# A change to a kernel

A Trainium2 kernel in Tile. Each change is traced through the code before it is run; then its result is given, and at the end why.

## The inputs

From the reference program:

~~~python
D_MODEL = 1024
BATCH = 1
SEQ = 1024
DEPTH = 1
CHUNK = 64
D_MIX = D_MODEL
HEAD_DIM = 64
GROUP_W = D_MIX // 4
A_GROUPS = GROUP_W // HEAD_DIM
A_BLOCK = 128
B_HEADS = GROUP_W // HEAD_DIM
B_PREV_CHUNKS = 8
B_BAND = (B_PREV_CHUNKS + 1) * CHUNK
REL_CLIP = 128
C_HEADS = GROUP_W // HEAD_DIM
IDX_HEADS = 8
IDX_DIM = 64
TOPK_MAX = 256
Q_BLOCK = 128
T5_BUCKETS = 32
T5_MAX_DIST = 128
N_MEM = 256
M_HEADS = GROUP_W // HEAD_DIM
DEEPNORM_ALPHA = (2 * DEPTH) ** 0.25
DEEPNORM_BETA = (8 * DEPTH) ** -0.25
LN_EPS = 1e-5
SPLITS = (GROUP_W, GROUP_W, GROUP_W,
          GROUP_W, GROUP_W, GROUP_W, GROUP_W,
          GROUP_W, GROUP_W, GROUP_W, GROUP_W,
          IDX_HEADS * IDX_DIM, IDX_DIM, IDX_HEADS,
          GROUP_W, GROUP_W)
D_IN = sum(SPLITS)
kernel_name = "hybrid_streaming_gmlp_band_dsa_mem"
_first_inputs = setup_inputs
_narrow_inputs = setup_inputs
~~~

The reference program's inputs, by name, type and shape:

~~~text
x: float32 [1, 1024, 1024]
mem: float32 [1, 256, 1024]
ln_in_g: float32 [1024]
ln_in_b: float32 [1024]
w_in: float32 [1, 1024, 3912]
b_in: float32 [1, 3912]
a_ln_g: float32 [1, 256]
a_ln_b: float32 [1, 256]
a_ws: float32 [1, 4, 128, 128]
a_bs: float32 [1, 4, 128]
b_rel: float32 [1, 4, 257]
t5_table: float32 [32, 4]
w_mem_kv: float32 [1, 1024, 512]
w_out: float32 [1, 1024, 1024]
b_out: float32 [1, 1024]
ln_g: float32 [1, 1024]
ln_b: float32 [1, 1024]
~~~

## The kernel

This version passes the check below. Parts that the changes do not touch are left out, as marked.

~~~python
import math
from contextlib import ExitStack
import numpy as np
import concourse.bass as bass
import concourse.tile as tile
from concourse import mybir
from concourse.masks import make_identity
from concourse._compat import with_exitstack
F32 = mybir.dt.float32
F32R = mybir.dt.float32r
F16 = mybir.dt.float16
BF16 = mybir.dt.bfloat16
U16 = mybir.dt.uint16
F8 = mybir.dt.int8
U32 = mybir.dt.uint32
AF = mybir.ActivationFunctionType
ALU = mybir.AluOpType
AX = mybir.AxisListType
PSUM = bass.MemoryType.PSUM
DRAM = bass.MemoryType.DRAM
P = 128
NB = 8
KT = 8
SEQ = 1024
DM = 1024
EPS = 1e-5
ALPHA = 2.0 ** 0.25
NEG = -1e30
LOW = -2e38
PSHIFT = 14.0 * math.log(2.0)
TOPK = 256
C0_FIRST, LATE = (0, 1, 6, 7, 5), "17 16 15 14 04 13 03 12 02 11 10"
HR = 2
BOOST_Q = 2000
WH = (0, 0)
MHB = 2
LAG_O = 14
OB, LB = 400, 0
LG_AT = 0
PRELOAD = (6,)
FIRST_LOADS = "xgmxmwxwx"
ML_V = (6,)
HR_V = 6
LB_V = (7, 6)
HR_S4 = 3
WO_V = 0
LAG, LAG_T, LAG_S, LAG_C = 22, 15, 4, 6
INDEX_ORDER, EARLY = "h0 q2 h1 q3 h2 h3", "a0 a1 m0 m1"
B0_ORDER, B1_ORDER, C0_PROJ = "g0 v1 g1 k0 k1", "q0 q1 k0 k1 v0 g0 v1 g1", "k0 k1 q0 q1 v0 g0 v1 g1"
RATES = (48, 64, 64, 64)
PRI = 10 ** 6
PACE = ((10,), (8,), (9,), (10,), (15,))
MASKS = (6, 7, 5), (4, 3, 2)
C1_STEPS = 40
C1_ORDER, C1_HELD, HELD_PARTS, HELD_STEPS = "k0 k1 v1 q1 v0 g1", "q0 g0", 5, 16
OUT_FROM, OUT_PER = 3, 1
S4, EV, WB, SB, BOOST = 8, 4, 5, 4, 400
TB = 4
INDEX_GROUPS = (2, 3), (4,), (5,), (6,), (7,)
BANKS = {"pp": 2, "qk": 2, "pt": 3, "pv": 1}
A_U, A_V, A_G, B_Q, B_K, B_V, B_G = 0, 256, 512, 768, 1024, 1280, 1536
C_Q, C_K, C_V, C_G, I_Q, I_K, I_W, M_Q, M_G = 1792, 2048, 2304, 2560, 2816, 3328, 3392, 3400, 3656
def f32(ap):
    return ap.bitcast(F32)
@with_exitstack
def tile_trunk(ctx, tc, x, mem, ln_in_g, ln_in_b, w_in, b_in, a_ln_g, a_ln_b, a_ws, a_bs,
               b_rel_rev, t5_table, w_mem, w_out, b_out, ln_g, ln_b, bucket1h, out):
    nc = tc.nc
    G, SP = nc.gpsimd, nc.sync
    class Engine:
        def __init__(self, engine):
            self.engine, self.after, self.last = engine, None, None
        def __getattr__(self, name):
            op = getattr(self.engine, name)
            def run(*a, **k):
                ins = op(*a, **k)
                self.last = ins.ins
                if self.after is not None:
                    tc.add_manual_dep(ins.ins, self.after.name, mybir.DependencyInfo(
                        mybir.DependencyClass.NoSync, mybir.DependencyReason.DATA), reason="filler")
                return ins
            return run
    PE, V, S = Engine(nc.tensor), Engine(nc.vector), Engine(nc.scalar)
    def run(steps):
        while True:
            try:
                next(steps)
            except StopIteration as e:
                return e.value
    cp = ctx.enter_context(tc.tile_pool(name="cp", bufs=1))
    gp = ctx.enter_context(tc.tile_pool(name="gp", bufs=1))
    ps = ctx.enter_context(tc.tile_pool(name="ps", bufs=1, space=PSUM))
    dp = ctx.enter_context(tc.tile_pool(name="dp", bufs=1, space=DRAM))
    ident = cp.tile([P, P], F32, name="ident")
    make_identity(nc, ident)
    mhalf = cp.tile([P, 1], F32, name="mhalf")
    V.memset(mhalf, -0.5)
    shift1 = cp.tile([P, 1], F32, name="shift1")
    V.memset(shift1, PSHIFT)
    one = cp.tile([P, 1], BF16, name="one")
    S.activation(one, mhalf, AF.Copy, scale=-2.0)
    def bcast(t, vec):
        n = vec.shape[-1]
        SP.dma_start(out=t, in_=bass.AP(tensor=vec.tensor, offset=vec.offset, ap=[[0, P], [1, n]]))
    def rstd_of(var, tmp):
        G.tensor_scalar(tmp, var, EPS, 0.0, ALU.add, ALU.add)
        G.tensor_tensor(tmp, tmp, mhalf, ALU.pow)
    col = {}
    bias = cp.tile([P, 31], F32, name="bias")
    hbias = cp.tile([P, 31], F32, name="hbias")
    spans = ((0, 26, P), (I_K, 1, 72), (M_Q, 4, P))
    for c0, n, _ in spans:
        for t in range(n):
            col[c0 + t * P] = len(col)
    def load_biases():
        V.memset(hbias, 0.0)
        for c0, n, m in spans:
            a = col[c0]
            SP.dma_start(out=bias[:m, a:a + n], in_=b_in[c0:c0 + n * m].rearrange("(t p) -> p t", p=m))
            V.tensor_scalar(hbias[:m, a:a + n], bias[:m, a:a + n], 0.5, None, ALU.mult)
    h_dram = [dp.tile([P, DM], F32, name=f"h_dram{r}") for r in range(NB)]
    gate_dram = [[dp.tile([P, 512], F32, name=f"gate{k}_{i}") for i in range(2)] for k in range(KT)]
    mix_dram = [dp.tile([P, KT, P], F32, name=f"mix{r}") for r in range(NB)]
    rows_dram = {g: dp.tile([4, 384], F32, name=f"rows_dram{g}") for g in "BC"}
    near_dram = {g: dp.tile([P, 4, 384], F32, name=f"near_dram{g}") for g in "BC"}
    hT = [[gp.tile([P, KT, 512], F32R, tag="big", bufs=4, name=f"hT{part}{i}") for part in "hl"] for i in range(2)]
    def hh(k, a, b):
        return hT[a // 512][0][:, k, a % 512:a % 512 + b - a]
    def hl(k, a, b):
        return hT[a // 512][1][:, k, a % 512:a % 512 + b - a]
    def s4(name, dt=F32R, shape=(P, SEQ)):
        return gp.tile(list(shape), dt, tag="s4", bufs=S4, name=name)
    def small(shape, name, bufs=3):
        return gp.tile(list(shape), F32, tag=name, bufs=bufs, name=name)
    def lane(base):
        was = tc.cur_priority
        tc.cur_priority = base
        return was
    ep = ctx.enter_context(ExitStack())
    E = ep.enter_context(tc.tile_pool(name="ep", bufs=1))
    def ev(name, bufs=EV):
        return E.tile([P, 512], F32, tag="ev", bufs=bufs, name=name)
    def bank(tag, name=None):
        return ps.tile([P, 512], F32, tag=tag, bufs=BANKS[tag], name=name or tag)
    loads = []
    def wblock(w, c0, m=P):
        raw = E.tile([P, KT, P], F32, tag="raw", bufs=2, name="raw")
        loads.append(SP.dma_start(out=raw[:, :, :m], in_=w[:, c0:c0 + m].rearrange("(k p) c -> p k c", p=P)).ins)
        ts = []
        if m < P:
            narrow = [gp.tile([P, 2, KT // 2, m], F32R, tag=tag, bufs=1, name="wnar") for tag in ("planes", "score6")]
        for q in range(2):
            t = E.tile([P, 2, 4, P], F32R, tag="w", bufs=WB, name="wblk") if m == P else narrow[q]
            r = raw[:, 4 * q:4 * q + 4, :m]
            if WH[0] <= len(loads) < WH[1]:
                G.tensor_scalar(t[:, 0], r, 1.0, 0.0, ALU.mult, ALU.add)
            else:
                S.activation(t[:, 0], r, AF.Copy)
            G.tensor_sub(t[:, 1], r, f32(t[:, 0]))
            ts.append(t)
        return ts
    def project(t, a, b, m=P, hi=hh, lo=hl, tag="pp"):
        acc = bank(tag, "acc")
        for k in range(KT):
            wh, wl = t[k // 4][:, 0, k % 4, :m], t[k // 4][:, 1, k % 4, :m]
            PE.matmul(acc[:m, :b - a], wh, hi(k, a, b), start=(k == 0), stop=False)
            PE.matmul(acc[:m, :b - a], wh, lo(k, a, b), start=False, stop=False)
            PE.matmul(acc[:m, :b - a], wl, hi(k, a, b), start=False, stop=(k == KT - 1))
            yield
        return acc
    HALVES = ((0, 512), (512, 1024))
    def silu_of(acc, bcol):
        hb = hbias[:, bcol:bcol + 1]
        xh, t = ev("xh"), ev("t")
        S.activation(xh, acc, AF.Identity, bias=hb, scale=0.5)
        S.activation(t, acc, AF.Tanh, bias=hb, scale=0.5)
        V.scalar_tensor_tensor(t, t, 1.0, xh, ALU.add, ALU.mult)
        return t
    def gelu_of(acc, bcol):
        xh, t = ev("xh"), ev("t")
        S.activation(xh, acc, AF.Identity, bias=hbias[:, bcol:bcol + 1], scale=0.5)
        S.activation(t, xh, AF.Square)
        G.tensor_scalar(t, t, 4 * 0.044715, 1.0, ALU.mult, ALU.add)
        G.tensor_mul(t, t, xh)
        S.activation(t, t, AF.Tanh, scale=2.0 * math.sqrt(2.0 / math.pi))
        V.scalar_tensor_tensor(t, t, 1.0, xh, ALU.add, ALU.mult)
        return t
    def v_parts(vT, dst, nblk, tag="pp"):
        pt = bank(tag, "vt")
        for j in range(nblk):
            PE.transpose(pt[:, j * P:(j + 1) * P], vT[:, j * P:(j + 1) * P], ident)
        src = pt[:, :nblk * P].rearrange("p (r h d) -> p r h d", r=nblk, h=2)
        res = ev("vr")
        rest = res[:, :nblk * P].rearrange("p (r h d) -> p r h d", r=nblk, h=2)
        S.activation(dst[:, :, :, 0, :], src, AF.Copy)
        V.tensor_sub(rest, src, dst[:, :, :, 0, :])
        S.activation(dst[:, :, :, 1, :], rest, AF.Copy)
        G.tensor_sub(dst[:, :, :, 2, :], rest, dst[:, :, :, 1, :])
    def two_heads(q, k, pieces):
        last = None
        for accs, c, n, qs, ks in pieces:
            for t, (x, y) in enumerate(((q[0], k[0]), (q[1], k[0]), (q[0], k[1]))):
                for odd in range(2):
                    rows = slice(64 * odd, 64 * odd + 64)
                    ins = PE.matmul(accs[odd][:, c:c + n], x[rows, qs:qs + P], y[rows, ks:ks + n],
                                    start=(t == 0), stop=(t == 2))
                    if last is not None:
                        tc.add_manual_dep(ins.ins, last.name, mybir.DependencyInfo(
                            mybir.DependencyClass.NoSync, mybir.DependencyReason.DATA), reason="in turn")
                    last = ins.ins
    def two_banks():
        return bank("qk"), bank("pt", "qk")
    def pieces_of(n):
        return {640: ((0, 384), (384, 640)), 768: ((0, 384), (384, 768)), 896: ((0, 384), (384, 896)),
                1024: ((0, 512), (512, 1024))}.get(n, ((0, n),))
    g_in = s4("g_in", F32)
    b_col = cp.tile([P, KT], F32, name="b_col")
    mT = [s4(f"mT{i}", F32R, (P, 4, 256)) for i in range(4)]
    def x_load(rb):
        tag = ("S", "S", "S", "S", "s4", "score7", "v3", "v3")[rb]
        xt = gp.tile([P, DM], F32, tag=tag, bufs={"S": SB, "v3": 2, "s4": S4}.get(tag, 1), name="xt")
        SP.dma_start(out=xt, in_=x[rb * P:(rb + 1) * P, :])
        return xt
    def x_rows(rb, xt):
        st = E.tile([P, 2, 6], F32, tag="st", bufs=2, name="st")
        V.bn_stats(st[:, 0], xt[:, :512])
        V.bn_stats(st[:, 1], xt[:, 512:])
        mv = E.tile([P, 2], F32, tag="mv", bufs=2, name="mv")
        V.bn_aggr(mv, st)
        rs = E.tile([P, 1], F32, tag="rs", bufs=2, name="rs")
        with tc.high_priority(offset=BOOST):
            rstd_of(mv[:, 1:2], rs)
        V.scalar_tensor_tensor(xt, xt, mv[:, 0:1], g_in, ALU.subtract, ALU.mult)
        with tc.high_priority(offset=BOOST):
            S.activation(xt, xt, AF.Copy, scale=rs)
    def x_parts(half, xts):
        high, rest = hT[half]
        for k in range(KT):
            pt = bank(("pt", "qk")[k % 2], "xT")
            for j in range(4):
                PE.transpose(pt[:, j * P:(j + 1) * P], xts[j][:, k * P:(k + 1) * P], ident)
            begin = S.activation(high[:, k, :], pt, AF.Identity, bias=b_col[:, k:k + 1])
            end = V.scalar_tensor_tensor(rest[:, k, :], pt, b_col[:, k:k + 1], f32(high[:, k, :]), ALU.add, ALU.subtract)
        return end.ins, begin.ins
    def mem_load(r):
        mt = s4("mt", F32)
        SP.dma_start(out=mt, in_=mem[r * P:(r + 1) * P, :])
        return mt
    def mem_parts(r, mt):
        for q in range(2):
            pt = bank("pt")
            for j in range(4):
                k = 4 * q + j
                PE.transpose(pt[:, j * P:(j + 1) * P], mt[:, k * P:(k + 1) * P], ident)
            src, dst = pt.rearrange("p (a b) -> p a b", a=4), slice(r * P, (r + 1) * P)
            S.activation(mT[q][:, :, dst], src, AF.Copy)
            V.tensor_sub(mT[2 + q][:, :, dst], src, f32(mT[q][:, :, dst]))
    def mhi(k, a, b):
        return mT[k // 4][:, k % 4, a:b]
    def mlo(k, a, b):
        return mT[2 + k // 4][:, k % 4, a:b]
    def gate_half(t, c0, kt, i, tag="pp"):
        acc = yield from project(t, *HALVES[i], tag=tag)
        with tc.high_priority(offset=BOOST):
            g = silu_of(acc, col[c0])
        SP.dma_start(out=gate_dram[kt][i], in_=g)
    def parts_half(t, c0, parts, a, b, boost=BOOST):
        hi, lo = parts
        acc = yield from project(t, a, b)
        n, bc = b - a, bias[:, col[c0]:col[c0] + 1]
        with tc.high_priority(offset=boost):
            S.activation(hi[:, a:b], acc[:, :n], AF.Identity, bias=bc)
            V.scalar_tensor_tensor(lo[:, a:b], acc[:, :n], bc, f32(hi[:, a:b]), ALU.add, ALU.subtract)
    farB = cp.tile([P, 384], BF16, name="farB")
    V.memset(farB, 0.0)
    V.memset(farB[64:128, 0:64], NEG)
    xts, mts, w_kv = [], [], []
    for what in FIRST_LOADS:
        if what == "x":
            xts.append(x_load(len(xts)))
        if what == "m":
            mts.append(mem_load(len(mts)))
        if what == "w":
            w_kv.append(wblock(w_mem, len(w_kv) * P))
        if what == "g":
            bcast(g_in, ln_in_g)
    SP.dma_start(out=b_col, in_=ln_in_b.rearrange("(t p) -> p t", p=P))
    load_biases()
    for r in range(2):
        mem_parts(r, mts[r])
    for rb in range(4):
        x_rows(rb, xts[rb])
    def kv_of_mem(i):
        t = ev("kv")
        for pair in range(2):
            acc = run(project(w_kv[2 * i + pair], 0, 256, P, mhi, mlo))
            S.activation(t[:, pair * 256:pair * 256 + 256], acc[:, :256], AF.Copy)
            if not i:
                w_kv.append(wblock(w_mem, 256 + pair * P))
        return t
    km = kv_of_mem(0)
    first_half = x_parts(0, xts)
    vm = kv_of_mem(1)
    wik = wblock(w_in, I_K, 72)
    wmg = wblock(w_in, M_G)
    ikh = s4("ikh")
    ikl = s4("ikl")
    iwT = s4("iwT", F32)
    def ik_half(a, b):
        acc = run(project(wik, a, b, 72))
        bk = col[I_K]
        with tc.high_priority(offset=BOOST):
            for lo in (0, 64):
                S.activation(ikh[lo:lo + 64, a:b], acc[0:64, :], AF.Identity, bias=bias[0:64, bk:bk + 1])
            S.activation(iwT[64:72, a:b], acc[64:72, :], AF.Identity, bias=bias[64:72, bk:bk + 1])
            for lo in (0, 64):
                V.scalar_tensor_tensor(ikl[lo:lo + 64, a:b], acc[0:64, :], bias[0:64, bk:bk + 1],
                                       f32(ikh[0:64, a:b]), ALU.add, ALU.subtract)
    with tc.issue_after(loads[3]):
        xts += [x_load(rb) for rb in range(4, NB)]
    ik_half(0, 512)
    with tc.issue_after(first_half[0]):
        for rb in range(4, NB):
            x_rows(rb, xts[rb])
    run(gate_half(wmg, M_G, 6, 0, "pv"))
    second_half = x_parts(1, xts[4:])
    v3m_t = s4("v3m", BF16, (P, 2048))
    v3m = [v3m_t[:, 768 * i:768 * i + 768].rearrange("p (r h t d) -> p r h t d", r=2, h=2, t=3) for i in range(2)]
    for pair in range(2):
        v_parts(vm[:, pair * 256:pair * 256 + 256], v3m[pair], 2)
    ik_half(512, 1024)
    run(gate_half(wmg, M_G, 6, 1, "pv"))
    iw = cp.tile([P, NB, 8], F32, name="iw")
    km_t = s4("km", F32R, (P, 2, 2, 256))
    kmem = [(km_t[:, 0, i, :], km_t[:, 1, i, :]) for i in range(2)]
    with tc.issue_after(second_half[0]), tc.issue_after(second_half[1]):
        S.activation(km_t[:, 0], km.rearrange("p (i n) -> p i n", i=2), AF.Copy)
        V.tensor_sub(km_t[:, 1], km.rearrange("p (i n) -> p i n", i=2), f32(km_t[:, 0]))
    def near_table(g, t):
        SP.dma_start(out=rows_dram[g], in_=t)
        SP.dma_start(out=near_dram[g], in_=rows_dram[g].unsqueeze(0).to_broadcast([P, 4, 384]))
    def table_loads():
        rev, oh = ev("rev")[:4, :257], ev("oh")[:32, :384]
        tab = E.tile([32, 4], F32, name="tab")
        SP.dma_start(out=rev, in_=b_rel_rev)
        SP.dma_start(out=oh, in_=bucket1h)
        SP.dma_start(out=tab, in_=t5_table)
        return rev, oh, tab
    def tables(rev, oh, tab):
        nbt = ev("nbt")[:4, :384]
        V.memset(nbt, 0.0)
        V.tensor_scalar(nbt[:, 127:383], rev[:, 0:256], rev[:, 0:1], 8.0, ALU.subtract, ALU.mult)
        near_table("B", nbt)
        ptc = bank("pv", "oh")
        PE.matmul(ptc[:4, :384], tab, oh, start=True, stop=True)
        nct = ev("nct")[:4, :384]
        V.tensor_copy(nct, ptc[:4, :384])
        near_table("C", nct)
    RBS = list(range(2, NB))
    score = {rb: gp.tile([P, (rb + 1) * P], F32, name=f"score{rb}", tag=f"score{rb}") for rb in RBS}
    def iq_tile(j):
        t = wblock(w_in, I_Q + j * P)
        q = [s4("iqh"), s4("iql")]
        for a, b in ((256, 512), (512, 1024)):
            run(parts_half(t, I_Q + j * P, q, a, b, BOOST_Q))
        return q
    def index_heads(j, q):
        for rbs in INDEX_GROUPS:
            rs = {rb: [gp.tile([P, 1024], F32, tag="S", bufs=SB, name="relu") for _ in range(2)] for rb in rbs}
            pieces = [(rb, a, b, two_banks()) for rb in rbs for a, b in pieces_of((rb + 1) * P)]
            two_heads(q, (ikh, ikl), [(accs, 0, b - a, rb * P, a) for rb, a, b, accs in pieces])
            for rb, a, b, accs in pieces:
                for odd in range(2):
                    S.activation(rs[rb][odd][:, a:b], accs[odd][:, :b - a], AF.Relu, scale=0.125)
            for rb in rbs:
                n = (rb + 1) * P
                for odd in range(2):
                    h = 2 * j + odd
                    r = rs[rb][odd]
                    if h == 0:
                        V.tensor_scalar(score[rb], r[:, :n], iw[:, rb, h:h + 1], None, ALU.mult)
                    else:
                        V.scalar_tensor_tensor(score[rb], r[:, :n], iw[:, rb, h:h + 1], score[rb], ALU.mult, ALU.add)
    def gelu_half(t, c0, i):
        acc = yield from project(t, *HALVES[i])
        with tc.high_priority(offset=BOOST):
            return gelu_of(acc, col[c0])
    def gate_of_a(p):
        wu, wg = wblock(w_in, A_U + p * P), wblock(w_in, A_G + p * P)
        for i in range(2):
            u = yield from gelu_half(wu, A_U + p * P, i)
            acc = yield from project(wg, *HALVES[i], tag="pv")
            with tc.high_priority(offset=BOOST):
                g = silu_of(acc, col[A_G + p * P])
                G.tensor_mul(u, u, g)
            SP.dma_start(out=gate_dram[p][i], in_=u)
    table_parts = table_loads()
    iqs = [iq_tile(0)]
    with tc.issue_after(loads[-1]):
        for rb in range(NB):
            SP.dma_start(out=h_dram[rb], in_=xts[rb])
    tables(*table_parts)
    iqs.append(iq_tile(1))
    ptw = bank("pv", "iwt")
    for rb in range(NB):
        PE.transpose(ptw[:, rb * 8:rb * 8 + 8], iwT[64:72, rb * P:(rb + 1) * P], ident[64:72, 64:72])
    S.activation(iw, ptw[:, :64].rearrange("p (a b) -> p a b", a=NB), AF.Copy, scale=8.0 ** -0.5)
    wg7 = []
    def gates_of(order):
        for what, j in order.split():
            if what == "a":
                yield from gate_of_a(int(j))
            if what == "m":
                wg7.append(wg7[0] if wg7 else wblock(w_in, M_G + P))
                yield from gate_half(wg7[0], M_G + P, 7, int(j))
    for what, j in INDEX_ORDER.split():
        j = int(j)
        if what == "q":
            iqs.append(iq_tile(j))
        if what == "h":
            index_heads(j, iqs[j])
        run(gates_of(f"{what}{j}"))
        if what == "h" and j == 3:
            for rb in RBS:
                V.memset(score[rb][0:64, (rb + 1) * P - 64:(rb + 1) * P], LOW)
    def spread(pt, n):
        t = gp.tile([P, 10, P], F16, tag="pT", bufs=TB, name="pT")
        ph, pl = [t[:, a:a + 4].rearrange("p j q -> p (j q)") for a in (0, 4)]
        S.activation(ph[:, :n], pt[:, :n], AF.Copy)
        V.tensor_sub(pl[:, :n], pt[:, :n], ph[:, :n])
        return [ph[:, j * P:(j + 1) * P] for j in range(n // P)], [pl[:, j * P:(j + 1) * P] for j in range(n // P)]
    def turned(sc, n):
        row, nb = sc.bitcast(F16), n // P
        both = 4 * n <= 2048
        high, rest = row[:, 2 * n:3 * n], row[:, 3 * n:4 * n] if both else row[:, :n]
        G.tensor_scalar(high, sc[:, :n], 1.0, 0.0, ALU.mult, ALU.add)
        G.tensor_sub(rest, sc[:, :n], high)
        t = gp.tile([P, 10, P], F16, tag="pT", bufs=TB, name="pT")
        if both:
            SP.dma_start_transpose(out=t[:, :2 * nb, :], in_=row[:, 2 * n:4 * n])
        else:
            SP.dma_start_transpose(out=t[:, :nb, :], in_=high)
            SP.dma_start_transpose(out=t[:, nb:2 * nb, :], in_=rest)
        return [t[:, j] for j in range(nb)], [t[:, nb + j] for j in range(nb)]
    def pv_mm(pv, j, ph, pl, v3, first, last):
        PE.matmul(pv[:, j * 192:j * 192 + 192], ph, v3.rearrange("p t d -> p (t d)"),
                  start=first, stop=False)
        PE.matmul(pv[:, j * 192:j * 192 + 128], pl, v3[:, 0:2].rearrange("p t d -> p (t d)"),
                  start=False, stop=last)
    done = []
    def normalized(pv, rsum, kt):
        ri = small([P, 2], "ri")
        V.reciprocal(ri, rsum)
        o = small([P, 2, 64], "o", 2)
        done.append(V.tensor_reduce(o, pv[:, :384].rearrange("p (h t d) -> p h d t", h=2, t=3), AX.X, ALU.add).ins)
        for odd in range(2):
            S.activation(o[:, odd], o[:, odd], AF.Copy, scale=ri[:, odd:odd + 1])
        return o
    def gated(o, gate, dst):
        pt = bank("pt")
        PE.transpose(pt[:, :P], o.rearrange("p h d -> p (h d)"), ident)
        V.tensor_mul(dst, pt[:, :P], gate)
    def gate_of(kt, rb):
        t = gp.tile([P, P], F32, tag="gate", bufs=2, name="gate")
        SP.dma_start(out=t, in_=gate_dram[kt][rb // 4][:, (rb % 4) * P:(rb % 4 + 1) * P])
        return t
    def store_mix(kt, rb, t):
        SP.dma_start(out=mix_dram[rb][:, kt, :], in_=t)
    class Item:
        def __init__(self, scores, turn, values, close=None):
            self.scores, self.turn, self.values, self.close = scores, turn, values, close
    def parts_of(items):
        n = len(items)
        parts = []
        for t in range(n + 3):
            now, prev, prev2, prev3 = [items[t - d] if 0 <= t - d < n else None for d in range(4)]
            if now:
                parts.append(now.scores)
            if prev2:
                parts.append(prev2.values[-1])
            if prev:
                parts.append(prev.turn[0])
            if prev3 and prev3.close:
                parts.append(prev3.close)
            if prev:
                for turn, values in zip(prev.turn[1:], prev.values):
                    parts += [turn, values]
        return parts
    def parts_behind(items, d):
        n = len(items)
        parts = []
        for t in range(n + d + 1):
            now, then, past = [items[t - e] if 0 <= t - e < n else None for e in (0, d, d + 1)]
            if now:
                parts.append(now.scores)
            if then:
                parts.append(then.values[0])
            if past:
                parts.append(past.close)
            if then:
                parts += then.values[1:]
        return parts
    marks = []
    class Filler:
        def __init__(self, steps, engines, lag, priority=None):
            self.steps, self.engines, self.lag, self.owed, self.left = steps, engines, lag, 0.0, True
            self.priority = priority
        def take(self, n):
            self.owed += n
            while self.left and self.owed >= 1:
                self.owed -= 1
                if len(marks) >= self.lag:
                    for e in self.engines:
                        e.after = marks[-self.lag][e]
                if self.priority is not None:
                    was = lane(self.priority)
                self.left = next(self.steps, run) is not run
                if self.priority is not None:
                    self.priority = lane(was)
                for e in self.engines:
                    e.after = None
        def finish(self):
            while self.left:
                self.take(1)
    def mark():
        marks.append({e: e.last for e in (PE, V, S)})
    def weave(parts, steps=None, n=0, pacing=(), lag=LAG):
        fillers = [(Filler(steps, (PE,), lag), n)] if steps else []
        for part in parts:
            part()
            mark()
            for f, n in (*fillers, *pacing):
                f.take(n / len(parts))
        for f, _ in fillers:
            f.finish()
    def mix_of_m(pair, rbs, q):
        d = {}
        def scores():
            accs = two_banks()
            two_heads(q, kmem[pair], [(accs, 256 * r, 256, rb * P, 0) for r, rb in enumerate(rbs)])
            nb = small([P, 2, 2], "nb2")
            for odd in range(2):
                V.tensor_reduce(nb[:, odd], accs[odd].rearrange("p (r n) -> p r n", r=2), AX.X, ALU.max)
            S.activation(nb, nb, AF.Identity, bias=shift1, scale=-0.125)
            for r in range(2):
                d["rsum", r] = small([P, 2], "rsum", 5)
                sc = gp.tile([P, 1024], F32, tag="S", bufs=SB, name="sc")
                for odd in range(2):
                    S.activation(sc[:, odd * 256:odd * 256 + 256], accs[odd][:, 256 * r:256 * r + 256], AF.Exp,
                                 bias=nb[:, odd, r:r + 1], scale=0.125, accum_out=d["rsum", r][:, odd:odd + 1])
                d["p", r] = turned(sc, 512)
        def values(r):
            ph, pl = d["p", r]
            pv = bank(("pv", "pt")[r], "pv")
            for odd in range(2):
                for i in range(2):
                    pv_mm(pv, odd, ph[2 * odd + i], pl[2 * odd + i], v3m[pair][:, i, odd], i == 0, i == 1)
            d["o", r] = normalized(pv, d["rsum", r], 6)
        def close():
            for r, rb in enumerate(rbs):
                t = small([P, P], "mix", 2)
                gated(d["o", r], gate_of(6 + pair, rb), t)
                store_mix(6 + pair, rb, t)
        return Item(scores, [], [lambda: values(0), lambda: values(1)], close)
    def mix_of(kt, rb, kb0, st, near, far_of, last):
# ... lines 566 to 572 left out
        def scores():
            d["rsum"] = small([P, 2], "rsum", 5)
            d["sc"] = [gp.tile([P, 1024], F32, tag="S", bufs=SB, name="sc") for _ in range(2)]
# ... lines 576 to 578 left out
            pieces = [(a, b) for a, b in pieces_of(n)]
            for group in [pieces] if by_dma else [[piece] for piece in pieces]:
                banks = [two_banks() if by_dma else (bank("qk"), bank("qk")) for _ in group]
                two_heads(q, k, [(accs, 0, b - a, rb * P, kb0 * P + a) for accs, (a, b) in zip(banks, group)])
                for (a, b), accs, odd in [(*x, odd) for x in zip(group, banks) for odd in range(2)]:
                    for lo, hi in ((a, min(b, nfar)), (max(a, nfar), b)):
                        if lo >= hi:
                            continue
                        other = far_of(lo, hi) if hi <= nfar else nr[odd][:, 256 - n + lo:256 - n + hi]
                        i = nmx[odd]
                        V.tensor_tensor_reduce(d["sc"][odd][:, lo:hi], accs[odd][:, lo - a:hi - a], other, 0.125,
                                               mx[:, odd, i - 1:i] if i else -3e38, ALU.add, ALU.max, mx[:, odd, i:i + 1])
                        nmx[odd] += 1
            nb = small([P, 2], "nb")
# ... lines 593 to 598 left out
        def turn(odd, c):
            sc = d["sc"][odd]
            m = min(4, nk - c)
            pt = bank("pt")
            for j in range(m):
                PE.transpose(pt[:, j * P:(j + 1) * P], sc[:, (c + j) * P:(c + j + 1) * P], ident)
            d["p", odd, c] = spread(pt, m * P)
        def values(odd, c):
            if not odd and not c:
                d["pv"] = bank(("pv", "pt")[rb % 2 and by_dma], "pv")
            ph, pl = [part[c:] for part in d["p", odd]] if by_dma else d["p", odd, c]
            for j in range(min(4, nk - c)):
                pv_mm(d["pv"], odd, ph[j], pl[j], v3[:, kb0 + c + j, odd], c + j == 0, c + j == nk - 1)
            if odd and c == chunks[-1]:
                d["o"] = normalized(d["pv"], d["rsum"], kt)
        def close():
            last(lambda dst: gated(d["o"], gate_of(kt, rb), dst))
        steps = [(odd, c) for odd in range(2) for c in chunks]
        return [Item(scores, [] if by_dma else [lambda s=s: turn(*s) for s in steps], [lambda s=s: values(*s) for s in steps], close)]
    def queries_of_m(pair, q):
        wmq = wblock(w_in, M_Q + pair * P)
        q += [s4("mqh"), s4("mql")]
        for a, b in HALVES:
            yield from parts_half(wmq, M_Q + pair * P, q, a, b)
    def attention_of_m(pair, q):
        return parts_behind([mix_of_m(pair, (rb, rb + 1), q) for rb in range(0, NB, 2)], 1)
# ... lines 625 to 631 left out
    V.memset(wsn[0:64, :, 64:128], 0.0)
    pta = bank("pv", "wst")
    for g in range(4):
        PE.transpose(pta[:, g * P:(g + 1) * P], wsn[:, g, :], ident)
# ... lines 636 to 641 left out
    def a_norm(nat, vt):
        st = E.tile([P, 6], F32, tag="st", bufs=2, name="st")
        V.bn_stats(st, nat)
        mv = E.tile([P, 2], F32, tag="mv", bufs=2, name="mv")
        V.bn_aggr(mv, st)
        rs = E.tile([P, 1], F32, tag="rs", bufs=2, name="rs")
        rstd_of(mv[:, 1:2], rs)
        V.scalar_tensor_tensor(vt, nat, mv[:, 0:1], alg, ALU.subtract, ALU.mult)
        V.scalar_tensor_tensor(vt, vt, rs, alb, ALU.mult, ALU.add)
    def a_rows(ga):
        nat = s4("nat", F32)
        for r2 in range(2):
            pt = bank("pt", "avt")
            for r in range(2):
                for p in range(2):
                    c = (2 * r2 + r) * P
                    PE.transpose(pt[:, r * 256 + p * P:r * 256 + p * P + P], ga[p][:, c:c + P], ident)
            S.activation(nat[:, r2 * 512:r2 * 512 + 512], pt, AF.Copy)
        return nat
    gates_a = {}
    def a_norms(nat, r2):
        vts = gp.tile([P, 2, 256], F32, tag="vt", bufs=1, name="vt")
        for r in range(2):
            a_norm(nat[:, (2 * r2 + r) * 256:(2 * r2 + r + 1) * 256], vts[:, r])
        return vts
    def a_mix(vts, i, r2):
        if i not in gates_a:
            gates_a[i] = [gp.tile([P, 512], F32, tag="near", bufs=2, name="gate_a") for _ in range(2)]
# ... lines 670 to 683 left out
    def near_bias(g, pair):
        t = gp.tile([P, 2, 256], F32, tag="near", bufs=2, name=f"near{g}")
        d = near_dram[g]
        SP.dma_start(out=t, in_=bass.AP(tensor=d.tensor, offset=d.offset + 768 * pair + P - 1,
                                        ap=[[4 * 384 - 1, P], [384, 2], [1, 256]]))
        G.memset(t[0:64, :, 192:256], NEG)
        return t
    class Pair:
        def __init__(self, cq, ck, cv, cg, kt, pair, bank="pt"):
            self.c = [c + pair * P for c in (cq, ck, cv, cg)]
            self.kt, self.bank = kt + pair, bank
            self.w, self.turned = {}, []
        def weight(self, what):
            if what not in self.w:
                self.w[what] = wblock(w_in, self.c["qkvg".index(what)])
            return self.w[what]
        def piece(self, what, half):
            w, c = self.weight(what), self.c["qkvg".index(what)]
            if what == "q":
                if not hasattr(self, "q"):
                    self.q = [s4("qh"), s4("ql")]
                yield from parts_half(w, c, self.q, *HALVES[half])
            if what == "k":
                if not hasattr(self, "k"):
                    self.k = [s4("kh"), s4("kl")]
                yield from parts_half(w, c, self.k, *HALVES[half])
            if what == "g":
                yield from gate_half(w, c, self.kt, half)
            self.turn()
            if what == "v":
                if not hasattr(self, "v3"):
                    self.v3 = gp.tile([P, NB, 2, 3, 64], BF16, tag="v3", bufs=2, name="v3")
                acc = yield from project(w, *HALVES[half])
                with tc.high_priority(offset=BOOST):
                    vT = ev("vT")
                    S.activation(vT, acc, AF.Identity, bias=bias[:, col[c]:col[c] + 1])
                self.turned.append((vT, half))
        def turn(self):
            while self.turned:
                vT, half = self.turned.pop()
                v_parts(vT, self.v3[:, 4 * half:4 * half + 4], 4, self.bank)
        def all(self, order="q0 q1 v0 g0 v1 g1 k0 k1"):
            order = order.split()
            for i, (what, half) in enumerate(order):
                steps = self.piece(what, int(half))
                yield next(steps)
                if order[i + 1:] and order[i + 1][0] == "g":
                    self.weight("g")
                yield from steps
            self.turn()
        def stacks(self):
            return self.q, self.k, self.v3
    B = [Pair(B_Q, B_K, B_V, B_G, 2, p) for p in range(2)]
    C = [Pair(C_Q, C_K, C_V, C_G, 4, p, ("pt", "pp")[p]) for p in range(2)]
    mq = [[], []]
    ga = {}
    def gating_of_a(i, p):
        if not p:
            ga[i] = [None, None, [wblock(w_in, A_V), wblock(w_in, A_V + P)]]
        ga[i][p] = yield from gelu_half(ga[i][2][p], A_V + p * P, i)
    def first_filler():
        yield from gating_of_a(0, 0)
        yield from gating_of_a(0, 1)
        yield from queries_of_m(1, mq[1])
        nat = a_rows(ga[0])
        vts = a_norms(nat, 0)
        yield from gating_of_a(1, 0)
        steps = gating_of_a(1, 1)
        yield from some(steps, KT // 2)
        a_mix(vts, 0, 0)
        late.append(a_norms(nat, 1))
        yield from steps
    def some(steps, n):
        for _ in range(n):
            yield next(steps)
# ... lines 759 to 777 left out
    def junk():
        return gp.tile([P, 1024], BF16, tag="jk", bufs=1, name="jk")
    NR = len(RBS)
    NV = 3
    cnt = cp.tile([P, NR], F32, name="cnt")
    sgn = cp.tile([P, NR], F32, name="sgn")
    need = cp.tile([P, NR], F32, name="need")
    nn = cp.tile([P, NR], F32, name="nn")
    n511 = cp.tile([P, NR], F32, name="n511")
    nkey = cp.tile([P, NR], F32, name="nkey")
# ... lines 788 to 792 left out
    def search():
        thr = cp.tile([P, NR], U32, name="thr")
        cand = cp.tile([P, NR], U32, name="cand")
        bit = cp.tile([P, NR], U32, name="bit")
        c = cp.tile([P, NR], F32, name="c")
        v, s = slice(0, NV), slice(NV, NR)
        hi = cp.tile([P, NV], U32, name="hi")
        lo = cp.tile([P, NV], F32, name="lo")
        plane, low = [], []
        c0 = 0
        for i in range(NV):
            n = (RBS[i] + 1) * P
            plane.append(planes[:, c0:c0 + n])
            c0 += n
            V.tensor_copy(plane[-1], score[RBS[i]].bitcast(BF16).rearrange("p (n t) -> p n t", t=2)[:, :, 1])
            low.append(score[RBS[i]].bitcast(U16).rearrange("p (n t) -> p n t", t=2)[:, :, 0])
        V.memset(thr, 0)
        V.tensor_scalar(thr[:, s], thr[:, s], 1 << 31, None, ALU.bitwise_or)
        def counts_s():
            for i in range(NV, NR):
                n = (RBS[i] + 1) * P
                S.activation(E.tile([P, 1024], F8, tag="jka", bufs=1, name="jka")[:, :n], score[RBS[i]], AF.Sign,
                             bias=f32(cand[:, i:i + 1]), accum_out=c[:, i:i + 1])
        def settle(b):
            V.tensor_tensor(bit, c, bar, ALU.is_ge)
            V.scalar_tensor_tensor(thr, bit, b, thr, ALU.logical_shift_left, ALU.bitwise_or)
# ... lines 819 to 863 left out
    planes = gp.tile([P, max(2048, sum((rb + 1) * P for rb in RBS[:NV]))], BF16, tag="planes", bufs=1, name="planes")
# ... lines 865 to 871 left out
    bar = cp.tile([P, NR], F32, name="bar")
# ... lines 873 to 875 left out
        S.activation(score[rb], score[rb], AF.Copy, scale=sgn[:, i:i + 1])
    vth = cp.tile([P, NR], F32, name="vth")
    left = cp.tile([P, NR], F32, name="left")
# ... lines 879 to 897 left out
    def search_and_masks():
        yield from search()
        yield from masks(MASKS[0])
    topk = [Filler(search_and_masks(), (V, S), LAG_S, PRI)]
    def pace(i):
        return [(f, n) for f, n in zip(topk, PACE[i])]
    def early_steps():
        yield from gates_of(EARLY)
        yield from queries_of_m(0, mq[0])
    steps = early_steps()
    count = 2 * KT + sum({"a": 4, "m": 1}[what] * KT for what, _ in EARLY.split())
    weave([lambda: next(steps)] * count, None, 0, pace(0))
    run(steps)
    weave(attention_of_m(0, mq[0]), first_filler(), RATES[0], pace(1), LAG_T)
    weave(attention_of_m(1, mq[1]), second_filler(), RATES[1], pace(2), LAG_T)
    nearB = [near_bias("B", pair) for pair in range(2)]
    def mixes_of_b(pair):
        items = []
        for rb in range(NB):
            kb0 = max(0, rb - 4)
            nfar = max(0, (rb + 1 - kb0) * P - 256)
            def last(write, rb=rb):
                t = small([P, P], "mix", 2)
                write(t)
                store_mix(2 + pair, rb, t)
            items += mix_of(2 + pair, rb, kb0, B[pair].stacks(), lambda odd: nearB[pair][:, odd, :],
                            lambda lo, hi, nfar=nfar: farB[:, 384 - nfar + lo:384 - nfar + hi], last)
        return items
# ... lines 926 to 930 left out
    def mixes_of_c(pair, rb, last):
        n = (rb + 1) * P
        def near(odd):
            if rb < 2:
                return nearC[pair][:, odd, :]
            t = gp.tile([P, 256], F32, tag="comb", bufs=2, name="comb")
            G.tensor_add(t, score[rb][:, n - 256:n], nearC[pair][:, odd, :])
            return t
        return mix_of(4 + pair, rb, 0, C[pair].stacks(), near, lambda lo, hi: score[rb][:, lo:hi], last)
    stored, opened = set(), {}
    def mixes_of_c0(rb):
        def last(write):
            if rb in opened:
                opened[rb](4, write)
            else:
                t = small([P, P], "mix", 2)
                write(t)
                store_mix(4, rb, t)
            stored.add(rb)
        return mixes_of_c(0, rb, last)
# ... lines 951 to 954 left out
    L = None
    def mixes_of_c1(rb):
        d = {}
        def convert(a, b, src, eng):
            mh, ml = d["m"]
            S.activation(mh[:, a:b, :], src, AF.Copy)
            eng.tensor_sub(ml(a, b), src, f32(mh[:, a:b, :]))
        def load():
            opened[rb] = column
            if L:
                mh = L.tile([P, KT, P], F32R, tag="mh", bufs=MHB, name="mh")
                low = L.tile([P, KT, P], F32R, tag="ml", bufs=MHB, name="ml")
                raw = L.tile([P, KT, P], F32, tag="mixt", bufs=2, name="mixt")
                lows, raws = [[t[:, 0:4, :], t[:, 4:8, :]] for t in (low, raw)]
            else:
                mh = gp.tile([P, KT, P], F32R, tag="planes", bufs=1, name="mh")
                lows = [gp.tile([P, 4, P], F32R, tag=tag, bufs=1, name="ml") for tag in ("jk", "vt")]
                raws = [ev("mixt").rearrange("p (k c) -> p k c", k=4) for _ in range(2)]
            def ml(a, b):
                return lows[a // 4][:, a % 4:a % 4 + b - a, :]
            d["m"] = mh, ml
            for a, b in ((0, 4), (4, 5), (6, 8)) if rb in stored else ((0, 4), (6, 8)):
                src = raws[a // 4][:, a % 4:a % 4 + b - a, :]
                SP.dma_start(out=src, in_=mix_dram[rb][:, a:b, :])
                with tc.high_priority(offset=LB):
                    convert(a, b, src, V if rb in ML_V else G)
            ready.append((rb, mh, ml))
        def column(k, write):
            t = small([P, P], "mix", 2)
            write(t)
            with tc.high_priority(offset=OB):
                convert(k, k + 1, t.unsqueeze(1), V)
        def last(write):
            column(5, write)
            closed.add(rb)
        items = mixes_of_c(1, rb, last)
        first = items[0].scores
        def start():
            if rb not in opened and (L or not opened):
                load()
            first()
# ... lines 996 to 999 left out
    def hr_load(rb):
        hr = L.tile([P, DM], F32, tag="hr", bufs=HR, name="hr") if rb > HR_S4 else s4("hr", F32)
        SP.dma_start(out=hr, in_=h_dram[rb])
        return hr
    def project_out(rb, mh, ml):
        hr = hr_load(rb) if rb < NB - 1 else hr7
        if rb > HR_V:
            with tc.high_priority(offset=OB):
                V.scalar_tensor_tensor(hr, hr, ALPHA, bo, ALU.mult, ALU.add)
        else:
            G.tensor_scalar(hr, hr, ALPHA, 0.0, ALU.mult, ALU.add)
            G.tensor_add(hr, hr, bo)
        pieces = 2 if rb else 4
        width = DM // pieces
        st = L.tile([P, 4, 6], F32, tag="st", bufs=2, name="st")
        accs = []
        def step(i, k):
            c = slice(i * width, (i + 1) * width)
            acc = accs[c.start // 512][:, c.start % 512:c.start % 512 + width]
            wh, wl = [t[:, k % 4, c] for t in wo[k // 4]]
            PE.matmul(acc, mh[:, k, :], wh, start=(k == 0), stop=False)
            PE.matmul(acc, mh[:, k, :], wl, start=False, stop=False)
            PE.matmul(acc, ml(k, k + 1)[:, 0, :], wh, start=False, stop=(k == 5))
            if k == 5:
                with tc.high_priority(offset=OB):
                    V.tensor_add(hr[:, c], acc, hr[:, c])
                V.bn_stats(st[:, i], hr[:, c])
        left = [[5, 4, 7, 6, 3, 2, 1, 0] for _ in range(pieces)]
        while any(left):
            for i, ks in enumerate(left):
                if ks and (ks[-1] not in (4, 5) or rb in (stored, closed)[ks[-1] - 4]):
                    if i * width // 512 == len(accs):
                        accs.append(bank("pp", "acc"))
                    step(i, ks.pop())
                    break
            yield True
        mv = L.tile([P, 2], F32, tag="mv", bufs=2, name="mv")
        V.bn_aggr(mv, st[:, :pieces])
        rs = L.tile([P, 1], F32, tag="rs", bufs=2, name="rs")
# ... lines 1039 to 1041 left out
        if rb:
# ... lines 1043 to 1045 left out
            for c, lb in zip(halves, lbs):
                if rb > 1:
                    (V if rb in LB_V else G).tensor_add(hr[:, c], hr[:, c], lb)
                else:
                    V.scalar_tensor_tensor(hr[:, c], hr[:, c], rs, lb, ALU.mult, ALU.add)
            SP.dma_start(out=out[rows, :], in_=hr)
        else:
            for c, lb in zip(halves, lbs):
                V.scalar_tensor_tensor(hr[:, c], hr[:, c], mv[:, 0:1], lg[:, c], ALU.subtract, ALU.mult)
                V.scalar_tensor_tensor(hr[:, c], hr[:, c], rs, lb, ALU.mult, ALU.add)
                SP.dma_start(out=out[rows, c], in_=hr[:, c])
    def out_filler():
        while True:
            if ready:
                yield from project_out(*ready.pop(0))
            yield None
    items = []
    for what in LATE.split():
        items += (mixes_of_c0, mixes_of_c1)[int(what[0])](int(what[1]))
    parts = parts_of(items)
    wo = [[gp.tile([P, 4, DM], F32R, tag="big", bufs=4, name=f"wo{part}{i}") for part in "hl"] for i in range(2)]
    for k in range(KT):
        hi, lo = [t[:, k % 4, :] for t in wo[k // 4]]
        raw = E.tile([P, DM], F32, tag="raw", bufs=2, name="rawo")
        SP.dma_start(out=raw, in_=w_out[k * P:(k + 1) * P, :])
        for half in range(2):
            c = slice(half * 512, half * 512 + 512)
            S.activation(hi[:, c], raw[:, c], AF.Copy)
            (V if k % 2 < half * WO_V else G).tensor_sub(lo[:, c], raw[:, c], f32(hi[:, c]))
    weave_part = parts[:HELD_PARTS]
    held = C[1].all(C1_HELD)
    weave(weave_part, held, HELD_STEPS)
    ep.close()
    L = ctx.enter_context(tc.tile_pool(name="lp", bufs=1, reuse_waits="tile"))
# ... lines 1080 to 1082 left out
    bo = L.tile([P, DM], F32, name="bo")
    bcast(bo, b_out)
    shift = L.tile([P, DM], F32, tag="hr", bufs=HR, name="shift")
    bcast(shift, ln_in_b)
    with tc.high_priority(offset=OB):
        V.scalar_tensor_tensor(bo, shift, ALPHA, bo, ALU.mult, ALU.add)
    rest = parts[HELD_PARTS:]
    steps = out_filler()
    weave_rest = Filler(steps, (PE,), LAG_O)
    for i, part in enumerate(rest):
        part()
        if i == LG_AT:
            lg = gp.tile([P, DM], F32, tag="planes", bufs=1, name="lg")
            bcast(lg, ln_g)
            lbs = [gp.tile([P, 512], F32, tag=tag, bufs=1, name="lb") for tag in ("jk", "vt")]
# ... lines 1098 to 1104 left out
_SHAPES = ["x", "mem", "ln_in_g", "ln_in_b", "w_in", "b_in", "a_ln_g", "a_ln_b", "a_ws", "a_bs",
           "b_rel_rev", "t5_table", "w_mem_kv", "w_out", "b_out", "ln_g", "ln_b", "bucket1h"]
def _bucket_one_hot():
    m = np.zeros((32, 384), np.float32)
    for t in range(383):
        rel = t - 255
        n = abs(rel)
        b = n if n < 8 else 7 + sum(n >= e for e in (8, 12, 16, 23, 32, 46, 64, 91))
        m[b + (16 if rel > 0 else 0), t] += 8.0
        m[15, t] -= 8.0
    return m
def kernel(**inputs):
# ... lines 1117 to 1123 left out
    for name in _SHAPES:
        v = a[name]
        while v.ndim > 1 and v.shape[0] == 1:
            v = v[0]
        v = np.ascontiguousarray(v)
        arrays["in_" + name] = v
        args.append(nc.dram_tensor("in_" + name, v.shape, mybir.dt.from_np(v.dtype), kind="ExternalInput").ap())
    o = nc.dram_tensor("out", (SEQ, DM), F32, kind="ExternalOutput").ap()
# ... lines 1132 to 1136 left out
~~~

## The check

Each version is built for the chip and then run in the instruction-level simulator with its race detector on. The run must end, and the outputs must be finite and agree with the reference within bounds. A version can fail by a data race, a semaphore race, a deadlock, NaN or inf, wrong values, a read of memory that it has not written, or a refusal by the build. The simulator fills memory that was never written with NaN and refuses most reads of bytes that still belong to an earlier tile. Tile gives a tile its slot at its first write; tiles of one tag take their slots in the order in which the code first writes them, while other ready work may be reordered; a deadlock over slots is found when the kernel is built. The race detector takes semaphore waits and drains, with what follows from them, as order. Queue order serves between TensorE's matmuls and transposes, except in the row-tile case below; on another engine it does not order a compute instruction's write after an earlier compute instruction's read, whatever the distance. It also counts as data races, when nothing orders them, two engines on one PSUM bank and 32-partition quadrant, reads included; two matmuls from different row tiles of one tiling mode into one bank and quadrant; and two Pool instructions in which different Q7 cores both read or both write the same 16 partitions, the cores being counted from each operand's start partition. A wait on an engine's compute instruction covers its earlier compute instructions. Most reads of SBUF or PSUM bytes last written under another tensor's name are refused, padding included.

## Change 1, to the kernel above

~~~diff
--- before.py
+++ after.py
@@ -264,9 +264,9 @@
         with tc.high_priority(offset=BOOST):
             g = silu_of(acc, col[c0])
         SP.dma_start(out=gate_dram[kt][i], in_=g)
-    def parts_half(t, c0, parts, a, b, boost=BOOST):
+    def parts_half(t, c0, parts, a, b, boost=BOOST, tag="pp"):
         hi, lo = parts
-        acc = yield from project(t, a, b)
+        acc = yield from project(t, a, b, tag=tag)
         n, bc = b - a, bias[:, col[c0]:col[c0] + 1]
         with tc.high_priority(offset=boost):
             S.activation(hi[:, a:b], acc[:, :n], AF.Identity, bias=bc)
@@ -362,7 +362,7 @@
         t = wblock(w_in, I_Q + j * P)
         q = [s4("iqh"), s4("iql")]
         for a, b in ((256, 512), (512, 1024)):
-            run(parts_half(t, I_Q + j * P, q, a, b, BOOST_Q))
+            run(parts_half(t, I_Q + j * P, q, a, b, BOOST_Q, "pv" if b > 512 else "pp"))
         return q
     def index_heads(j, q):
         for rbs in INDEX_GROUPS:
~~~

### Trace

1. Hunk one gives `parts_half` a parameter `tag="pp"` and hands it to `project(t, a, b, tag=tag)`; it touches the PSUM tag of the accumulator only. Hunk two, in `iq_tile`, passes `"pv" if b > 512 else "pp"` after `BOOST_Q`: the span (256, 512) keeps "pp", the span (512, 1024) takes "pv". No SBUF tag, shape, semaphore or DRAM index changes.

2. Argument binding. The signature is `parts_half(t, c0, parts, a, b, boost=BOOST, tag="pp")`. The call gives t, `I_Q + j * P`, q, a, b, `BOOST_Q`, then the string: seven positionals for seven parameters. `queries_of_m` and `piece` call with five, so they keep "pp". `project(t, a, b, m=P, hi=hh, lo=hl, tag="pp")` receives the tag by keyword. For b = 512, `b > 512` is false; for b = 1024 it is true.

3. Shape and space. `bank(tag, name)` makes `[P, 512]` F32, 2048 bytes a partition, one bank. `BANKS` is pp 2, qk 2, pt 3, pv 1, total 8 banks of 2 KiB; no new tag appears, so the sum stays 8. The span 512 to 1024 has width 512 and fills `acc[:128, :512]` exactly. Its operands are unchanged: `hh(k, 512, 1024)` gives `hT[1][0][:, k, 0:512]`, written by `x_parts(1, ...)` earlier in the code.

4. Does the single "pv" slot close a cycle? Users in code order around the calls: `gate_half(wmg, M_G, 6, 0, "pv")`, then `..., 1, "pv"`, then `iq_tile(0)` second span, then `ptc` in `tables`, then `iq_tile(1)` second span, then `ptw`, then for order "h0 q2 h1 q3 h2 h3" the spans of q2 and q3. After each, its readers are emitted before the next "pv" tile is first written.

5. Trip j = 0: 24 matmuls write pv, then `S.activation(hi[:, a:b], ...)` and `V.scalar_tensor_tensor(lo[:, a:b], ...)` read it. Both readers need q's s4 slots and biases only. `ptc` is written next, by a matmul of `tab` and `oh`, read by `V.tensor_copy(nct, ...)`. `nct` is an "ev" tile, 4 slots; rev, oh, nbt and nct are the four. nct may have to wait for an older ev reader, but `rev`, `oh` are loaded by DMA and `nbt` reads only rev; none of these needs a later "pv" tile.

6. Trip j = 1: its span waits for `nct`'s copy. `s4` has 8 slots: ikh, ikl, iwT, v3m, km stay live, leaving 3 or so after mt, mT and g_in go. Does q1's `iqh`, `iql` need slots freed by something behind pv? iq0 is held until `index_heads(0)`, which comes after q1 in code. Live by then: ikh, ikl, iwT, v3m, km, iqh0, iql0 make 7, and iqh1, iql1 would make 9 against 8 slots.

7. Correcting that count: the passing version has the same s4 allocations in the same order, so a slot must come free. iwT's last reader is the loop of transposes into `ptw`, which follows `iq_tile(1)`. So the tile that needs the ninth slot, `iql1`, waits for iwT's release, by `ptw`'s transposes. In the former kernel iq1's accumulators sit in "pp" and `ptw` in "pv", so the transposes run ahead and free iwT.

8. Now the ordering: `ptw` shares "pv" with iq1's second span, which is first written earlier. `iql1` is first written by the (256, 512) span's `V.scalar_tensor_tensor(lo[:, a:b]...)`, on pp. The pv acc of span (512, 1024) is released when its V reader has written `iql[:, 512:1024]`, which needs iql1's slot. `ptw` needs pv released; iwT is released after ptw; iql1 needs iwT. That is a cycle if the count of 9 is right.

9. Check the count. s4 in order: g_in, mT0..3, mt0, mt1, x_load(4), ikh, ikl, iwT, v3m, km, iqh0, iql0, iqh1, iql1. g_in dies after `x_rows`, mT after `kv_of_mem(1)`, mt after `mem_parts`, the x tile after `SP.dma_start(out=h_dram[rb], in_=xts[rb])`. Long-lived: ikh, ikl are read in every `index_heads`; v3m and km are read by `mix_of_m`, much later. iq0 is read in `index_heads(0)`, needing `iw`, copied out of `ptw`, only for scores; its matmuls do not need iw.

10. Could iq0 die first? `index_heads(0)` reads q through qk and pt banks, relu into "S" tiles, SB 4, each released by the V op that takes `iw[:, rb, h:h + 1]`. Group (2, 3) fills all 4 S tiles, and group (4,) then needs iw, hence ptw. So iq0 cannot be released without `ptw` either. The cycle stands both ways.

11. Forecast: no data hazard arises from the tag, as Tile orders reuse of the bank, but the slot wait of `iql1` on iwT, iwT on `ptw`, and `ptw` on the pv accumulator that `iql1` must drain should be found as a deadlock at the build.

Verdict before the run: it deadlocks (chance of passing: 6 in 100).

### Result

The version deadlocked.

~~~text
DeadlockException: Deadlock detected!
Tile gate_2558 (needed by I-2559, InstDMACopy from kernel.py::465) is waiting for a slot of tag 'gate' (without tag= or offset=, a tile's tag is its name) of pool 'gp' (bufs=2); all of that tag's slots are held by gate_2411, gate_2418.
Tile iql_784 (needed by I-811, InstTensorScalarPtr from kernel.py::76) is waiting for a slot of tag 's4' of pool 'gp' (bufs=8); all of that tag's slots are held by ikh_430, ikl_431, iqh_700, iqh_783, iql_701, iwT_432, km_677, v3m_598.
Tile iwt_839 (needed by I-840, InstMatmult from kernel.py::76) is waiting for a slot of tag 'pv' of pool 'ps' (bufs=1); all of that tag's slots are held by acc_812.
Tile raw_1749 (needed by I-1750, InstDMACopy from kernel.py::148) is waiting for a slot of tag 'raw' (without tag= or offset=, a tile's tag is its name) of pool 'ep' (bufs=2); all of that tag's slots are held by raw_1547, raw_1555.
Tile relu_877 (needed by I-895, InstActivation from kernel.py::76) is waiting for a slot of tag 'S' of pool 'gp' (bufs=4); all of that tag's slots are held by relu_849, relu_850, relu_851, relu_852.
Tile qk_903 (needed by I-907, InstMatmult from kernel.py::76) is waiting for a slot of tag 'qk' (without tag= or offset=, a tile's tag is its name) of pool 'ps' (bufs=2); all of that tag's slots are held by qk_879, qk_881.
Tile wblk_1552 (needed by I-1553, InstActivation from kernel.py::76) is waiting for a slot of tag 'w' of pool 'ep' (bufs=5); all of that tag's slots are held by wblk_1163, wblk_1166, wblk_1549, wblk_975, wblk_978.
Tile acc_1171 (needed by I-1172, InstMatmult from kernel.py::76) is waiting for a slot of tag 'pp' of pool 'ps' (bufs=2); all of that tag's slots are held by acc_785, acc_983.
If the tiles on a line above must be live at the same time, raise bufs= for their tag or give some of them another tag.
  line 1132, in kernel: with tile.TileContext(nc, schedule_with_timeline_sim=True) as tc:
~~~

## Trying a fix

Step 8 found it: iql_784 lacks an 's4' slot (bufs=8) while iwT_432 holds one, and iwt_839 waits for acc_812 on 'pv'. The repair must write `ptw` and free iwT before `iq_tile(1)` takes "pv"; moving `ptw` keeps the new tag.

~~~diff
--- before.py
+++ after.py
@@ -401,9 +401,9 @@
             SP.dma_start(out=h_dram[rb], in_=xts[rb])
     tables(*table_parts)
-    iqs.append(iq_tile(1))
     ptw = bank("pv", "iwt")
     for rb in range(NB):
         PE.transpose(ptw[:, rb * 8:rb * 8 + 8], iwT[64:72, rb * P:(rb + 1) * P], ident[64:72, 64:72])
     S.activation(iw, ptw[:, :64].rearrange("p (a b) -> p a b", a=NB), AF.Copy, scale=8.0 ** -0.5)
+    iqs.append(iq_tile(1))
     wg7 = []
     def gates_of(order):
~~~

With `ptw` first, its transposes need only iwT, `ident` and the bank that `nct`'s copy frees. They release iwT, `iql` of tile 1 gets its slot, and its "pv" accumulator drains. Tiles 2 and 3 wait only for heads already written in the code, which have `iw`. No tile is added, and `ptw` still follows `ptc`. The remaining risk is a later slot cycle or an ordering change that the first deadlock hid. Chance of passing: 88 in 100.

The patched version passed the check.

The run confirms that `ptw` ahead of `iq_tile(1)` ends the deadlock with both hunks of the change kept; the patched version was not run on a chip. It cures the cycle, and gives up the freedom of tile 1's second span to run before `iw` is copied. "The repair must write `ptw`" is too strong: a tag of its own for iwT, space allowing, would also do. "wait only for heads" is false: tiles 2 and 3 also need "raw", "w" and PSUM slots.

## Why change 1 failed

The rule is one slot per tile, handed out within a tag in the order in which the code first writes the tiles; it comes from the check's statement. A one-slot tag therefore makes each user wait until the readers of the user before it have run. Before the change tile 1 accumulated in "pp", so the transposes into `ptw` waited on "pv" only for `ptc`'s copy, and iwT could go.

On a chip. The build stops while the instructions are being ordered, so no program exists and nothing reaches a chip.

The trace in hindsight. Steps 6 to 8 decided it, and step 10 closed the escape through `index_heads`; the message's line on the relu tiles agrees with it. One slip: step 9's list "g_in, mT0..3, mt0, mt1, x_load(4), ikh" is not the order of first writes, in which mt0 and mt1, loaded by `FIRST_LOADS`, precede mT, written in `mem_parts`; nor is it the order of the calls, in which ikh, ikl and iwT come before `x_load(4)`. The chain does not rest on that. The message settles the count that step 8 left open with "if the count of 9 is right": eight holders and one tile waiting.

To carry over. When an accumulator is moved to a one-bank PSUM tag, list that tag's later users and check whether one of them must run to free a slot that one of the accumulator's own readers waits for, such as the SBUF slot of its output.
